# A change to a kernel

A Trainium2 kernel in Tile. Each change is traced through the code before it is run; then its result is given, and at the end why.

## The inputs

From the reference program:

~~~python
D_MODEL = 1024
BATCH = 1
SEQ = 256
DEPTH = 2
CHUNK = 64
Q_BLOCK = 128
HEAD_DIM = 64
D_MIX = D_MODEL
A_HEADS = 6
A_LEFT_CHUNKS = 8
A_REL_MAX = 128
A_NUM_REL = CHUNK + A_REL_MAX
B_HEADS = 5
IDX_HEADS = 8
IDX_DIM = 32
TOPK_MAX = 256
C_HEADS = 5
C_Q_RANK = 384
C_KV_RANK = 256
C_NOPE = 64
C_ROPE = 32
C_V = 64
D_FF = 2816
ROPE_THETA = 10000.0
EPS = 1e-6
NEG = -1e30
A_W = A_HEADS * HEAD_DIM
B_W = B_HEADS * HEAD_DIM
C_W = C_HEADS * C_V
IN_SIZES = (A_W, A_W, A_W, B_W, B_W, B_W, IDX_HEADS * IDX_DIM, IDX_DIM, IDX_HEADS,
            C_Q_RANK, C_KV_RANK, C_ROPE)
D_IN = 3 * A_W + 3 * B_W + IDX_HEADS * IDX_DIM + IDX_DIM + IDX_HEADS + C_Q_RANK + C_KV_RANK + C_ROPE
DEPTH_2 = 1
CTX_LEN = 256
GRID_W = 64
ML_WIDTH = D_MODEL // 2
ML_HEADS = 4
ML_HEAD_DIM = ML_WIDTH // ML_HEADS
ML_CHUNK = 128
GLA_WIDTH = D_MODEL - ML_WIDTH
GLA_HEADS = 4
GLA_DV = GLA_WIDTH // GLA_HEADS
GLA_KEY_WIDTH = GLA_WIDTH // 2
GLA_DK = GLA_KEY_WIDTH // GLA_HEADS
GLA_RANK = 16
def setup_inputs(seed=0):
    out = dict(first_inputs(seed))
    for name, value in second_inputs(seed + 1).items():
        if name != "x":
            out[name + "_2"] = value
    return out
def setup_inputs(seed=0):
    import zlib
    import numpy as np
    out = dict(_drawn_inputs(seed))
    spreads = {}
    factors = {'a_rel_bias': 3.405,
     'c_q_norm': 8.0,
     'c_kv_norm': 6.835,
     'ffn2_norm': 3.423,
     'b_mod_2': 2.813,
     'norm1_g_2': 7.836,
     'ml_norm_g_2': 64.0,
     'gla_alpha_b_2': 7.131,
     'gla_norm_g_2': 21.65,
     'norm2_g_2': 52.08,
     'norm_f_g_2': 8.463,
     'ml_conv_w_2': 6.406}
    for name, (base, spread) in spreads.items():
        noise = np.random.default_rng([zlib.crc32(name.encode()), seed]).standard_normal(out[name].shape)
        drawn = base * np.exp(spread * noise) if base else spread * noise
        out[name] = jnp.asarray(drawn.astype(out[name].dtype))
    for name, factor in factors.items():
        out[name] = (out[name] * factor).astype(out[name].dtype)
    return out
~~~

## The kernel

This version passes the check below. Parts that the changes do not touch are left out, as marked.

~~~python
from contextlib import ExitStack
import numpy as np
import concourse.bass as bass
import concourse.tile as tile
from concourse import mybir
F32 = mybir.dt.float32
F32R = mybir.dt.float32r
I32 = mybir.dt.int32
U32 = mybir.dt.uint32
U8 = mybir.dt.uint8
AF = mybir.ActivationFunctionType
OP = mybir.AluOpType
AX = mybir.AxisListType
D, T, FF = 1024, 256, 2816
KT, FT = D // 128, FF // 128
AH, BH, CH, IH = 6, 5, 5, 8
EPS = 1e-6
NEG = -1e30
LOW = -3e38
def tiles_of(w, cols):
    w = np.asarray(w)
    kt = w.shape[0] // 128
    w = np.concatenate([w, np.zeros((w.shape[0], 1), w.dtype)], axis=1).reshape(kt, 128, -1)
    return w[:, :, np.asarray(cols)].transpose(1, 2, 0, 3)
def span(a, n=128):
    return list(range(a, a + n))
def rows_of(w):
    w = np.asarray(w)
    return w.reshape(-1, 128, w.shape[1]).transpose(1, 0, 2)
def col_of(v):
    return np.asarray(v).reshape(-1, 128).T
OFF = {}
_o = 0
for _n, _s in (("aq", 384), ("ak", 384), ("av", 384), ("bq", 320), ("bk", 320), ("bv", 320), ("iq", 256),
               ("ik", 32), ("iw", 8), ("cq", 384), ("ckv", 256), ("kr", 32)):
    OFF[_n] = _o
    _o += _s
def win_tiles():
    o = OFF
    ik, kr = span(o["ik"], 32), span(o["kr"], 32)
    t0 = ik + ik + kr + ik
# ... lines 42 to 49 stand in the diff
    c, s = np.cos(ang).T, np.sin(ang).T
    n = 128 // d
    return (np.concatenate([c, c] * n, 0).astype(np.float32), np.concatenate([-s, s] * n, 0).astype(np.float32))
# ... lines 53 to 57 left out
def block1_arrays(i):
    f = lambda n: np.asarray(i[n])
    a = {}
    for n in ("ffn1", "ffn2"):
        g, u, d = f(n + "_w_gate"), f(n + "_w_up"), f(n + "_w_down")
        ff = [span(128 * j) for j in range(FT)]
        a[n + "_gu"] = np.stack([
            np.stack([tiles_of(g[l], ff), tiles_of(u[l], ff)], 2).transpose(1, 0, 2, 3, 4).reshape(FT, 128, 2048)
            for l in range(2)])
        a[n + "_d"] = np.stack([
            tiles_of(d[l], [span(128 * m) for m in range(KT)]).transpose(1, 0, 2, 3).reshape(KT, 128, 2, 1408)
            .transpose(0, 2, 1, 3).reshape(2 * KT, 128, 1408) for l in range(2)])
    w = f("w_in")
    wt = win_tiles()
    a["win"] = np.stack([
        np.concatenate([tiles_of(w[l], wt), np.zeros((128, 1, KT, 128), np.float32)], 1)
        .reshape(128, 10, 2048).transpose(1, 0, 2) for l in range(2)])
    av = np.stack([rows_of(w[l][:, OFF["av"]:OFF["av"] + 384]) for l in range(2)])
    bv = np.stack([rows_of(np.concatenate([w[l][:, OFF["bv"]:OFF["bv"] + 320], w[l][:, OFF["iw"]:OFF["iw"] + 8]], 1))
                   for l in range(2)])
    a["win_av"] = av.reshape(2, 128, 2, 4 * 384).transpose(0, 2, 1, 3)
    a["win_bv"] = bv.reshape(2, 128, 2, 4 * 328).transpose(0, 2, 1, 3)
    hq = []
    for h in range(CH):
        c = span(96 * h)
# ... lines 83 to 91 stand in the diff
    ok = np.concatenate([k[:, :128] // 64 <= q // 64, k // 64 <= (q + 128) // 64], 1)
    mask = np.where(ok, np.float32(0), np.float32(NEG)).astype(np.float32)
    rb = f("a_rel_bias")[:, :, np.clip(rel, -63, 128) + 63]
    a["abias"] = np.where(ok, rb, np.float32(NEG)).astype(np.float32).transpose(0, 2, 1, 3)
    a["xT"] = f("x")[0].T.reshape(KT, 128, T).transpose(1, 0, 2).reshape(128, KT * T)
    c64, s64 = rope_table(64)
# ... lines 98 to 107 stand in the diff
               ("gr", 512), ("glr", 32)):
    OFF2[_n] = _o
    _o += _s
# ... lines 111 to 118 left out
                g[32 * d + 16 + r] = glr + 16 * d + r
    return g
def block2_arrays(i):
# ... lines 122 to 128 stand in the diff
    tl += [t("gr", j) for j in range(4)] + [[-1] * 128]
    w = f("w_in")[0]
    a["win2"] = tiles_of(w, tl).reshape(128, 11, 2048).transpose(1, 0, 2)
    a["win2_v"] = np.stack([rows_of(w[:, o[n]:o[n] + 512]).reshape(128, 2, 2048).transpose(1, 0, 2) for n in ("mv", "gv")])
    a["wout2"] = tiles_of(f("w_out")[0], [span(128 * m) for m in range(KT)]).reshape(128, 4, 2048).transpose(1, 0, 2)
    a["wq"] = tiles_of(f("peer_wq")[0], [span(128 * m) for m in range(16)]).reshape(128, 8, 2048).transpose(1, 0, 2)
    a["keysT"] = f("peer_keys")[0].transpose(0, 3, 1, 2).reshape(8, 128, 256)
    a["ut"] = f("peer_u")[0].reshape(128, 64, 2, KT, 128).transpose(1, 4, 2, 3, 0).reshape(64, 128, 2048)
    a["vt"] = f("peer_v")[0].reshape(128, 64, 2048).transpose(1, 0, 2)
    a["ctxT"] = f("ctx")[0].T.reshape(KT, 128, T).transpose(1, 0, 2).reshape(128, KT * T)
# ... lines 139 to 141 left out
    gb = np.append(f("ml_gate_b")[0], np.float32(0))[gate_rows(0, None)].reshape(128, 1)
# ... lines 143 to 151 left out
    outer = [("ident", np.eye(128, dtype=np.float32)),
# ... lines 153 to 155 left out
    parts = [("lr", lr.reshape(128, 512)), ("gb", gb), ("ab", col_of(f("gla_alpha_b")[0])),
# ... lines 157 to 161 left out
class W:
    def __init__(self, k, src, cols, cut):
        self.cut, self.H, self.L = cut, [], []
        for o in range(0, cols, cut):
            n = min(cut, cols - o)
            raw = k.wp.tile([128, 1024], F32, name="raw", tag="raw", bufs=5)
            k.nc.sync.dma_start(raw[:, :n], src[:, o:o + n])
            H = k.wp.tile([128, 1024], F32R, name="wH", tag="wH", bufs=3)
# ... lines 170 to 174 left out
    def at(self, c, n=128):
        i, c = divmod(c, self.cut)
        return self.H[i][:, c:c + n], self.L[i][:, c:c + n]
class K:
# ... lines 179 to 181 left out
    def wchunk(self, src, cols, cut=None):
        return W(self, src, cols, cut or cols // 2)
    def mm3(self, out, w, c, x, k, first, last, skip=False):
        mm = self.nc.tensor.matmul
        (H, L), (xH, xL) = w.at(c), x
        mm(out, H, xH[:, k], start=first, stop=False, skip_group_check=skip)
        mm(out, H, xL[:, k], start=False, stop=False, skip_group_check=skip)
        mm(out, L, xH[:, k], start=False, stop=last, skip_group_check=skip)
    def mm3t(self, out, x, k, t, w, c, n, first, last, pick=lambda v: v):
        mm = self.nc.tensor.matmul
        (H, L), (xH, xL) = w.at(c, n), x
        s = slice(128 * t, 128 * t + 128)
        mm(out, xH[:, k, s], pick(H), start=first, stop=False)
# ... lines 195 to 207 stand in the diff
        a = self.sp.tile([128, n], F32, name="ra", tag="ra", bufs=2)
        v.tensor_scalar(a.bitcast(I32), m.bitcast(I32), 1, None, op0=OP.logical_shift_right)
        v.tensor_scalar(y.bitcast(I32), a.bitcast(I32), -1, 0x5f3759df, op0=OP.mult, op1=OP.add)
        for _ in range(3):
            v.tensor_tensor(a, y, y, op=OP.mult)
            v.scalar_tensor_tensor(a, a, -0.5, m, op0=OP.mult, op1=OP.mult)
# ... lines 214 to 239 stand in the diff
        H = pool.tile([128, kt, T], F32R, name=tag + "H", tag=tag + "H", bufs=1)
        L = pool.tile([128, kt, T], F32R, name=tag + "L", tag=tag + "L", bufs=1)
        for k in range(kt):
            nc.scalar.activation(H[:, k], x[:, k], AF.Copy, scale=g[:, k:k + 1])
            nc.vector.scalar_tensor_tensor(L[:, k], x[:, k], g[:, k:k + 1], H[:, k].bitcast(F32),
                                           op0=OP.mult, op1=OP.subtract)
        return H, L
    def c(self, name, a=None, b=None):
        for seg, t in self.consts:
            if name in seg:
                o, n = seg[name]
                return t[:, o + (a or 0):o + (n if b is None else b)]
    def load_consts(self, pool, i):
        ap = self.ap["cst%d" % i]
# ... lines 254 to 260 stand in the diff
        with self.tc.tile_pool(name="ffn", bufs=1) as fp:
            hH = fp.tile([128, FT, T], F32R, name="hH")
            hL = fp.tile([128, FT, T], F32R, name="hL")
            for j in range(FT):
                w = self.wchunk(self.ap[name + "_gu"][l, j], 2048)
                p = self.bank().rearrange("p (a t) -> p a t", a=2)
                for a in range(2):
                    for k in range(KT):
                        self.mm3(p[:, a], w, (a * KT + k) * 128, xs, k, k == 0, k == KT - 1)
                gu = fp.tile([128, 2, T], F32, name="gu", bufs=2)
                nc.vector.tensor_tensor(gu, p, rb[:, None, :].to_broadcast([128, 2, T]), op=OP.mult)
                s = fp.tile([128, T], F32, name="s", bufs=2)
                nc.scalar.activation(s, gu[:, 0], AF.Silu)
                h = fp.tile([128, T], F32, name="h", bufs=2)
# ... lines 275 to 280 stand in the diff
                    w = self.wchunk(self.ap[name + "_d"][l, 2 * m + half], 1408, 768)
                    for k in range(11):
                        self.mm3(p, w, k * 128, (hH, hL), 11 * half + k, half + k == 0, half * 11 + k == FT - 1)
                nc.vector.scalar_tensor_tensor(x[:, m], p, 0.5, x[:, m], op0=OP.mult, op1=OP.add)
    def rope(self, dst, src, n, tab, rows=slice(0, 128), split=None):
# ... lines 286 to 288 left out
        for a in range(0, n, 2):
            b = min(n, a + 2)
            p = self.bank("at").rearrange("p (a t) -> p a t", a=2)[rows, :b - a]
# ... lines 292 to 294 left out
            bc = lambda v: v[rows, None, :].to_broadcast([hi - lo, b - a, T])
            nc.vector.tensor_tensor(t1, src[rows, a:b], bc(co), op=OP.mult)
            nc.vector.tensor_tensor(t2, p, bc(si), op=OP.mult)
            if split is None:
                nc.vector.tensor_tensor(dst[rows, a:b], t1, t2, op=OP.add)
            else:
# ... lines 301 to 307 stand in the diff
        mx = self.kp.tile([128, 4], F32, name="mx", bufs=4)
        for t, c in ((0, slice(0, 128)), (1, slice(128, 384))):
            nc.vector.tensor_tensor_reduce(out=z[:, c], in0=s[:, c], in1=bias[:, c], scale=1.0, scalar=LOW,
                                           op0=OP.add, op1=OP.max, accum_out=mx[:, t:t + 1])
        nm = self.kp.tile([128, 2], F32, name="nm", bufs=4)
        nc.vector.tensor_scalar(nm, mx[:, :2], -scale, None, op0=OP.mult)
        e = self.kp.tile([128, 384], F32, name="e", bufs=3)
        sm = self.kp.tile([128, 2], F32, name="sm", bufs=4)
        for t, c in ((0, slice(0, 128)), (1, slice(128, 384))):
            nc.scalar.activation(e[:, c], z[:, c], AF.Exp, bias=nm[:, t:t + 1], scale=scale,
                                 accum_out=sm[:, t:t + 1])
        rs = self.kp.tile([128, 2], F32, name="rs", bufs=4)
# ... lines 320 to 326 stand in the diff
        nc.scalar.activation(et, pt[:, :384], AF.Copy)
        nc.tensor.matmul(o, v(0), et[:, :256], start=True, stop=False)
        nc.tensor.matmul(o[:, 128:], v(1), et[:, 256:], start=False, stop=True)
    def mixer(self, l):
        nc, x = self.nc, self.x
        xs = self.split_scaled(x, self.c("g_mix", KT * l, KT * l + KT), KT)
# ... lines 333 to 340 stand in the diff
            for a in range(n):
                for k in range(KT):
                    self.mm3(p[:, a], w, (a * KT + k) * 128, xs, k, k == 0, k == KT - 1)
            return p
        def mul(out, p):
            nc.vector.tensor_tensor(out, p, rb[:, None, :].to_broadcast([128, out.shape[1], T]), op=OP.mult)
        ix = kp.tile([128, 3, T], F32, name="ix")
        cq = kp.tile([128, 3, T], F32, name="cq")
        ckv = kp.tile([128, 2, T], F32, name="ckv")
        bq = kp.tile([128, 2, T], F32, name="bq")
        bk = kp.tile([128, 2, T], F32, name="bk")
        b4 = kp.tile([128, 1, T], F32, name="b4")
        mul(ix[:, 0:2], pair(0))
        p = pair(1)
# ... lines 355 to 358 left out
        kr = kp.tile([128, T], F32, name="kr")
        nc.vector.tensor_copy(kr[64:96], ixr[64:96, 0])
        nc.vector.tensor_copy(ixr[64:96, 0], ixr[32:64, 0])
        def tokmajor(src, n, outw):
            ps = [self.bank() for _ in range(2)]
            for c in range(2):
                w = self.wchunk(self.ap[src][l, c], 4 * n)
                for k in range(4):
                    for t in range(2):
                        self.mm3t(ps[t][:, :n], xs, 4 * c + k, t, w, k * n, n, c + k == 0, c * 4 + k == KT - 1)
            for t in range(2):
                nc.scalar.activation(outw[:, t], ps[t][:, :n], AF.Copy, scale=rc[:, t:t + 1])
        bv = kp.tile([128, 2, 328], F32, name="bv")
# ... lines 372 to 374 left out
        sc = kp.tile([128, 384], F32, name="sc")
        for h in range(IH):
            r = slice(32 * (h % 4), 32 * (h % 4) + 32)
            d = self.bank("at")
# ... lines 379 to 382 left out
            nc.scalar.activation(rl, d[:, :384], AF.Relu, scale=32 ** -0.5)
            for t, c in ((0, slice(0, 128)), (1, slice(128, 384))):
                nc.vector.scalar_tensor_tensor(sc[:, c], rl[:, c], iw[:, t, h:h + 1],
                                               self.c("mask")[:, c] if h == 0 else sc[:, c],
                                               op0=OP.mult, op1=OP.add)
        p = pair(2)
        mul(cq[:, 1:3], p)
# ... lines 390 to 406 stand in the diff
        bkr = kp.tile([128, 2, T], F32, name="bkr")
        self.rope(bqr, bq, 2, "64")
        self.rope(bkr, bk, 2, "64")
        ak = kp.tile([128, 3, T], F32, name="ak")
        aq = kp.tile([128, 3, T], F32, name="aq")
        p = pair(6)
        mul(b4, p[:, 0:1])
        mul(ak[:, 0:1], p[:, 1:2])
        q4 = kp.tile([64, T], F32, name="q4")
        k4 = kp.tile([64, T], F32, name="k4")
        def put(a, t1, t2):
# ... lines 418 to 436 stand in the diff
            for k in range(2):
                self.mm3t(p[:, :320], ks, k, t, wk, k * 640, 640, k == 0, k == 1,
# ... lines 439 to 498 stand in the diff
        a = self.sp.tile([128, KT], F32, name="mA", tag="mA", bufs=2)
        nc.vector.scalar_tensor_tensor(a, sc, 1.0, g, op0=OP.add, op1=OP.mult)
        H = self.bp.tile([128, KT, T], F32R, name="xH", tag="xH", bufs=1)
        L = self.bp.tile([128, KT, T], F32R, name="xL", tag="xL", bufs=1)
        for k in range(KT):
            t = self.kp.tile([128, T], F32, name="mt", tag="mt", bufs=2)
            nc.vector.scalar_tensor_tensor(t, x[:, k], a[:, k:k + 1], rb, op0=OP.mult, op1=OP.mult)
            if dst is None:
                nc.scalar.activation(H[:, k], t, AF.Identity, bias=sh[:, k:k + 1])
                nc.vector.scalar_tensor_tensor(L[:, k], t, sh[:, k:k + 1], H[:, k].bitcast(F32), op0=OP.add,
                                               op1=OP.subtract)
            else:
                nc.scalar.activation(dst[:, k], t, AF.Identity, bias=sh[:, k:k + 1])
                nc.scalar.activation(H[:, k], dst[:, k], AF.Copy)
# ... lines 513 to 525 left out
        nc.scalar.activation(y, p, AF.Copy, scale=cw(1))
# ... lines 527 to 540 left out
        nc.scalar.activation(e, e, AF.Exp, scale=-1.0)
        nc.scalar.activation(e, e, AF.Ln, bias=1.0)
        nc.vector.tensor_tensor(dst, dst, e, op=OP.subtract)
    def side(self, xs, lat):
        nc, kp = self.nc, self.kp
        s = {}
        G = kp.tile([128, T], F32, name="G")
# ... lines 548 to 571 left out
        be = kp.tile([64, 2], F32, name="be")
# ... lines 573 to 576 left out
        ms, Ms = [], []
# ... lines 578 to 592 left out
        at = lambda d, j: (slice(32 * d, 32 * d + 32), slice(128 * (j ^ d), 128 * (j ^ d) + 128))
# ... lines 594 to 605 left out
        ab = kp.tile([128, 2, 64], F32, name="abc")
# ... lines 607 to 665 left out
        for n in range(2):
            ps = [self.bank() for _ in range(2)]
# ... lines 668 to 689 left out
        kt = kp.tile([128, 2, 4, 128], F32, name="kt", tag="C4")
# ... lines 691 to 735 left out
        for a in range(2):
            qs = [self.bank("at").rearrange("p (d c e) -> p d c e", d=2, c=2) for _ in range(2)]
            order = [[(3 - c if d else c) for c in range(4)] for d in range(2)]
# ... lines 739 to 747 left out
            for d in range(2):
                q = lambda c: qs[c % 2][:, d, c // 2]
                if lat:
                    nc.scalar.activation(SS[:, a, d, order[d][0]], self.S[a, d], AF.Copy)
                    for n in range(3):
                        c = order[d][n]
                        nc.vector.scalar_tensor_tensor(SS[:, a, d, order[d][n + 1]], SS[:, a, d, c],
                                                       eb[:, d, a, c:c + 1], q(c), op0=OP.mult, op1=OP.add)
                else:
                    S = self.g2.tile([128, 128], F32, name="S%d%d" % (a, d))
                    self.S[a, d] = S
                    nc.vector.tensor_copy(S, q(order[d][0]))
                    for c in order[d][1:]:
                        nc.vector.scalar_tensor_tensor(S, S, eb[:, d, a, c:c + 1], q(c), op0=OP.mult, op1=OP.add)
# ... lines 762 to 764 left out
    def norm_heads(self, h, dst, g, gate):
        nc, kp = self.nc, self.kp
        ss = kp.tile([128, 2, 4], F32, name="hss", bufs=2)
        for t in range(2):
# ... lines 769 to 775 stand in the diff
                nc.vector.tensor_scalar(h[:, t, n], h[:, t, n], r[:, 4 * t + n:4 * t + n + 1], None, op0=OP.mult)
        for n in range(4):
            q = self.bank("at")
            for t in range(2):
                nc.tensor.transpose(q[:, 128 * t:128 * t + 128], h[:, t, n], self.ident)
            y = kp.tile([128, T], F32, name="hy", bufs=2)
            nc.vector.scalar_tensor_tensor(y, q[:, :T], g[:, n:n + 1], gate[:, n], op0=OP.mult, op1=OP.mult)
            nc.scalar.activation(H[:, n], y, AF.Copy)
            nc.vector.tensor_tensor(L[:, n], y, H[:, n].bitcast(F32), op=OP.subtract)
    def mlstm_out(self, s, dst):
        nc, kp = self.nc, self.kp
# ... lines 787 to 789 left out
        for h in range(4):
# ... lines 791 to 795 left out
            for d in range(2):
# ... lines 797 to 804 left out
                sc = kp.tile([128, 2, 128], F32, name="msc", bufs=3)
# ... lines 806 to 834 left out
        nc, kp = self.nc, self.kp
# ... lines 836 to 893 left out
    def peer(self, dbg):
# ... lines 895 to 899 left out
        with ExitStack() as es:
# ... lines 901 to 903 left out
            G = []
# ... lines 905 to 920 left out
            with tc.tile_pool(name="route", bufs=1) as kp:
# ... lines 922 to 939 left out
                    s = kp.tile([128, 2, 2, 128], F32, name="ps", bufs=2)
# ... lines 941 to 962 left out
            G.append(op2.tile([128, 128 - N0, T], F32, name="G"))
# ... lines 964 to 992 left out
            acc = []
# ... lines 994 to 1012 left out
        with tc.tile_pool(name="end", bufs=1) as kp:
# ... lines 1014 to 1020 left out
            rb, _ = self.stats(x, KT, D)
# ... lines 1022 to 1024 left out
    def choose(self, kp, s, best, ij, i16):
# ... lines 1026 to 1042 left out
        for a in range(2):
            oh = kp.tile([128, 16, 16], F32, name="oh", bufs=2)
            v.tensor_tensor(oh, hlf[:, a, :, None].to_broadcast([128, 16, 16]),
                            i16[:, None, :].to_broadcast([128, 16, 16]), op=OP.is_equal)
            v.tensor_tensor(oh, oh, f16[:, a, None, :].to_broadcast([128, 16, 16]), op=OP.mult)
            v.tensor_reduce(out=ij[a], in_=oh, op=OP.add, axis=AX.X)
    def latents(self, dbg):
        tc, nc, x = self.tc, self.nc, self.x
        g = lambda j: self.mod[:, 8 * j:8 * j + 8, 0]
        gc = lambda j: self.mod[:, 8 * j:8 * j + 8, 1]
        rb, _ = self.stats(x, KT, D)
        for k in range(KT):
            nc.vector.scalar_tensor_tensor(x[:, k], x[:, k], self.c("g_fin", k, k + 1), rb, op0=OP.mult, op1=OP.mult)
        self.C = []
# ... lines 1057 to 1063 stand in the diff
            self.side(xs, False)
        with tc.tile_pool(name="lat", bufs=1) as self.kp:
            xs = self.modnorm(x, self.c("g1"), g(1), g(0))
            s = self.side(xs, True)
            oH = self.bp.tile([128, KT, T], F32R, name="xH", tag="xH", bufs=1)
            oL = self.bp.tile([128, KT, T], F32R, name="xL", tag="xL", bufs=1)
            self.mlstm_out(s, (oH, oL))
            self.gla_out(s, (oH, oL))
            for c in range(4):
                p = self.pair2(self.ap["wout2"][c], (oH, oL))
                for a in range(2):
                    k = 2 * c + a
                    nc.vector.scalar_tensor_tensor(x[:, k], p[:, a], g(2)[:, k:k + 1], x[:, k], op0=OP.mult, op1=OP.add)
        if dbg: nc.sync.dma_start(dbg[6], x)
        nc.sync.dma_start(self.xd, x)
        with tc.tile_pool(name="h2", bufs=1) as self.kp:
            self.h2 = self.modnorm(x, self.c("g2"), g(4), g(3))
    def run(self, dbg, part=None):
        tc, nc = self.tc, self.nc
        with ExitStack() as es:
            self.sp = es.enter_context(tc.tile_pool(name="s", bufs=1))
# ... lines 1085 to 1117 stand in the diff
        seg[n] = (o, v.shape[1])
# ... lines 1119 to 1129 stand in the diff
def kernel(**inputs):
    import concourse.bacc as bacc
    from concourse.bass_utils import run_bass_kernel_spmd
    arrays, segs = all_arrays(inputs)
    nc = bacc.Bacc("TRN2", target_bir_lowering=False, num_devices=1)
    ap = {n: nc.dram_tensor(n, v.shape, mybir.dt.from_np(v.dtype), kind="ExternalInput").ap() for n, v in arrays.items()}
# ... lines 1136 to 1139 left out
    y = r.results[0]["out"].reshape(128, KT, T).transpose(2, 1, 0).reshape(1, T, D)
    return np.ascontiguousarray(y)
~~~

## The check

Each version is built for the chip and then run in the instruction-level simulator with its race detector on. The run must end, and the outputs must be finite and agree with the reference within bounds. A version can fail by a data race, a semaphore race, a deadlock, NaN or inf, wrong values, a read of memory that it has not written, or a refusal by the build. The simulator fills memory that was never written with NaN and refuses most reads of bytes that still belong to an earlier tile. Tile gives a tile its slot at its first write; tiles of one tag take their slots in the order in which the code first writes them, while other ready work may be reordered; a deadlock over slots is found when the kernel is built.

## Change 1, to the kernel above

~~~diff
--- before.py
+++ after.py
@@ -42,8 +42,8 @@
     b4 = span(o["bq"] + 256, 64) + span(o["bk"] + 256, 64)
     return [t0, span(o["iq"]), span(o["iq"] + 128), span(o["cq"]), span(o["cq"] + 128), span(o["cq"] + 256),
             span(o["ckv"]), span(o["ckv"] + 128), span(o["bq"]), span(o["bq"] + 128), span(o["bk"]),
-            span(o["bk"] + 128), b4, span(o["ak"]), span(o["ak"] + 128), span(o["ak"] + 256),
-            span(o["aq"]), span(o["aq"] + 128), span(o["aq"] + 256)]
+            span(o["bk"] + 128), b4, span(o["ak"]), span(o["aq"]), span(o["ak"] + 128), span(o["aq"] + 128),
+            span(o["ak"] + 256), span(o["aq"] + 256)]
 def rope_table(d):
     inv = np.float32(10000.0) ** (-np.arange(0, d, 2, dtype=np.float32) / np.float32(d))
     ang = np.arange(T, dtype=np.float32)[:, None] * inv.astype(np.float32)[None, :]
@@ -83,9 +83,12 @@
         hq.append([v if v < 480 else -1 for v in c])
     a["uq"] = np.stack([tiles_of(f("c_w_uq")[l], hq).reshape(128, 1920) for l in range(2)])
     a["ukv"] = np.stack([rows_of(f("c_w_ukv")[l]).reshape(128, 1280) for l in range(2)])
-    a["wout"] = np.stack([
-        tiles_of(f("w_out")[l], [span(128 * m) for m in range(KT)]).reshape(128, 4, 2048).transpose(1, 0, 2)
-        for l in range(2)])
+    wo = []
+    for l in range(2):
+        t = tiles_of(f("w_out")[l], [span(128 * m) for m in range(KT)])
+        wo.append(np.concatenate([t[:, :6, 3:].reshape(128, -1), t[:, :6, :3].reshape(128, -1),
+                                  t[:, 6:, 3:].reshape(128, -1), t[:, 6:, :3].reshape(128, -1)], 1))
+    a["wout"] = np.stack(wo)
     q = np.arange(128)[:, None]
     k = np.arange(256)[None, :]
     rel = np.concatenate([q - k[:, :128], q + 128 - k], 1)
@@ -98,10 +101,10 @@
     c32, s32 = rope_table(32)
     parts = [("cos64", c64), ("sin64", s64), ("cos32", c32), ("sin32", s32), ("sw64", swap_matrix(64)),
              ("sw32", swap_matrix(32)), ("mask", mask),
-             ("g_ffn1", col_of(f("ffn1_norm"))), ("g_mix", col_of(f("mix_norm"))),
-             ("g_ffn2", col_of(f("ffn2_norm"))), ("g_cq", col_of(f("c_q_norm"))),
-             ("g_ckv", col_of(f("c_kv_norm"))), ("g_fin", col_of(f("final_norm")))]
-    return a, parts
+             ("g_cq", col_of(f("c_q_norm"))), ("g_ckv", col_of(f("c_kv_norm")))]
+    gains = [("g_ffn1", col_of(f("ffn1_norm"))), ("g_mix", col_of(f("mix_norm"))),
+             ("g_ffn2", col_of(f("ffn2_norm"))), ("g_fin", col_of(f("final_norm")))]
+    return a, gains, parts
 OFF2 = {}
 _o = 0
 for _n, _s in (("mq", 512), ("mk", 512), ("mv", 512), ("mo", 512), ("mg", 16), ("gq", 256), ("gk", 256), ("gv", 512),
@@ -122,7 +125,7 @@
     f = lambda n: np.asarray(i[n + "_2"])
     o = OFF2
     a = {}
-    a["wmod"] = (rows_of(f("w_mod")[0]).reshape(128, 4, 2, 12, 512).transpose(3, 1, 0, 2, 4).reshape(12, 4, 128, 1024))
+    a["wmod"] = f("w_mod")[0].reshape(KT, 128, 6 * D)
     t = lambda n, j: span(o[n] + 128 * j)
     tl = [gate_rows(o["mg"], o["glr"]), t("gk", 0), t("gk", 1)] + [t("mk", j) for j in range(4)]
     tl += [t("gq", 0), t("gq", 1)] + [t("mq", j) for j in range(4)] + [t("mo", j) for j in range(4)]
@@ -195,13 +198,7 @@
         mm(out, xH[:, k, s], pick(L), start=False, stop=False)
         mm(out, xL[:, k, s], pick(H), start=False, stop=last)
     def bank(self, name="mm"):
-        return self.ps.tile([128, 512], F32, name=name, tag=name, bufs=4)
-    def rsqrt(self, ss, n, dim):
-        nc = self.nc
-        v = nc.vector
-        m = self.sp.tile([128, n], F32, name="rm", tag="rm", bufs=2)
-        v.tensor_scalar(m, ss, 1.0 / dim, EPS, op0=OP.mult, op1=OP.add)
-        return self.rsqrt_of(m, n)
+        return self.ps.tile([128, 512], F32, name=name, tag=name, bufs=self.banks[name])
     def rsqrt_of(self, m, n):
         v = self.nc.vector
         y = self.sp.tile([128, n], F32, name="ry", tag="ry", bufs=2)
@@ -214,26 +211,36 @@
             v.scalar_tensor_tensor(y, a, 1.5, y, op0=OP.add, op1=OP.mult)
         return y
     def stats(self, x, kt, dim, tag="rb"):
+        return self.stats_many(((x, kt, dim, tag),))[0]
+    def stats_many(self, items):
         nc = self.nc
-        sq = self.qp.tile([128, KT, T], F32, name="sq", tag="sq", bufs=1)
-        nc.scalar.activation(sq[:, :kt], x[:, :kt], AF.Square)
-        n = kt
-        while n > 1:
-            h = n // 2
-            nc.vector.tensor_tensor(sq[:, :h], sq[:, :h], sq[:, n - h:n], op=OP.add)
-            n -= h
-        p = self.bank("at")
-        for t in range(2):
-            nc.tensor.matmul(p[:, t:t + 1], sq[:, 0, 128 * t:128 * t + 128], self.ones[:, :1], start=True, stop=True)
-        r = self.rsqrt(p[:, :2], 2, dim)
-        rc = self.sp.tile([128, 2], F32, name=tag + "c", tag=tag + "c", bufs=1)
-        nc.vector.tensor_copy(rc, r)
-        q = self.bank("at")
-        for t in range(2):
-            nc.tensor.transpose(q[:, 128 * t:128 * t + 128], rc[:, t:t + 1].to_broadcast([128, 128]), self.ident)
-        rb = (self.bp if tag == "rb" else self.kp).tile([128, T], F32, name=tag, tag=tag, bufs=1)
-        nc.scalar.activation(rb, q[:, :T], AF.Copy)
-        return rb, rc
+        n = len(items)
+        m = self.sp.tile([128, 2 * n], F32, name="rm", tag="rm", bufs=2)
+        for i, (x, kt, dim, tag) in enumerate(items):
+            sq = self.qp.tile([128, KT, T], F32, name="sq", tag="sq", bufs=1)
+            for a in range(0, kt, 2):
+                b = min(kt, a + 2)
+                nc.scalar.activation(sq[:, a:b], x[:, a:b], AF.Square)
+                if a:
+                    nc.vector.tensor_tensor(sq[:, :b - a], sq[:, :b - a], sq[:, a:b], op=OP.add)
+            nc.vector.tensor_tensor(sq[:, 0], sq[:, 0], sq[:, 1], op=OP.add)
+            p = self.bank("at")
+            for t in range(2):
+                nc.tensor.matmul(p[:, t:t + 1], sq[:, 0, 128 * t:128 * t + 128], self.ones[:, :1], start=True, stop=True)
+            nc.vector.tensor_scalar(m[:, 2 * i:2 * i + 2], p[:, :2], 1.0 / dim, EPS, op0=OP.mult, op1=OP.add)
+        r = self.rsqrt_of(m, 2 * n)
+        out = []
+        for i, (x, kt, dim, tag) in enumerate(items):
+            pool = self.bp if tag == "rb" else self.kp
+            rc = pool.tile([128, 2], F32, name=tag + "c", tag=tag + "c", bufs=1)
+            nc.vector.tensor_copy(rc, r[:, 2 * i:2 * i + 2])
+            q = self.bank("at")
+            for t in range(2):
+                nc.tensor.transpose(q[:, 128 * t:128 * t + 128], rc[:, t:t + 1].to_broadcast([128, 128]), self.ident)
+            rb = pool.tile([128, T], F32, name=tag, tag=tag, bufs=1)
+            nc.scalar.activation(rb, q[:, :T], AF.Copy)
+            out.append((rb, rc))
+        return out
     def split_scaled(self, x, g, kt, tag="x"):
         nc = self.nc
         pool = self.bp if tag == "x" else self.kp
@@ -254,7 +261,7 @@
         t = pool.tile([128, ap.shape[1]], F32, name="cst%d" % i)
         self.nc.sync.dma_start(t, ap)
         self.consts.append((self.segs[i], t))
-    def ffn(self, name, l):
+    def ffn(self, name, l, side=iter(())):
         nc, x = self.nc, self.x
         xs = self.split_scaled(x, self.c("g_" + name, KT * l, KT * l + KT), KT)
         rb, _ = self.stats(x, KT, D)
@@ -275,6 +282,7 @@
                 nc.vector.tensor_tensor(h, s, gu[:, 1], op=OP.mult)
                 nc.scalar.activation(hH[:, j], h, AF.Copy)
                 nc.vector.tensor_tensor(hL[:, j], h, hH[:, j].bitcast(F32), op=OP.subtract)
+                next(side, None)
             for m in range(KT):
                 p = self.bank()[:, :T]
                 for half in range(2):
@@ -301,7 +309,7 @@
                 split(a, t1, t2)
     def head(self, q, k, bias, scale, v, o):
         nc = self.nc
-        s = self.bank()
+        s = self.bank("s")
         nc.tensor.matmul(s[:, :128], q[:, :128], k[:, :128], start=True, stop=True)
         nc.tensor.matmul(s[:, 128:384], q[:, 128:], k, start=True, stop=True)
         z = self.kp.tile([128, 384], F32, name="z", bufs=2)
@@ -320,7 +328,7 @@
         nc.vector.reciprocal(rs, sm)
         for t, c in ((0, slice(0, 128)), (1, slice(128, 384))):
             nc.vector.tensor_scalar(e[:, c], e[:, c], rs[:, t:t + 1], None, op0=OP.mult)
-        pt = self.bank("at")
+        pt = self.bank("pt")
         for a in range(3):
             nc.tensor.transpose(pt[:, 128 * a:128 * a + 128], e[:, 128 * a:128 * a + 128], self.ident)
         et = self.kp.tile([128, 384], F32, name="et", bufs=3)
@@ -333,8 +341,6 @@
         rb, rc = self.stats(x, KT, D)
         kp = self.kp
         bc2 = rb[:, None, :].to_broadcast([128, 2, T])
-        ab = kp.tile([128, AH, 384], F32, name="ab")
-        nc.sync.dma_start(ab, self.ap["abias"][l])
         def pair(c, n=2):
             w = self.wchunk(self.ap["win"][l, c][:, :1024 * n], 1024 * n)
             p = self.bank().rearrange("p (a t) -> p a t", a=2)
@@ -390,17 +396,10 @@
         p = pair(3)
         mul(ckv, p)
         qs = self.split_scaled(cq, self.c("g_cq", 3 * l, 3 * l + 3), 3, "cq")
-        rq, _ = self.stats(cq, 3, 384, "rq")
         ks = self.split_scaled(ckv, self.c("g_ckv", 2 * l, 2 * l + 2), 2, "ck")
-        rk, rkc = self.stats(ckv, 2, 256, "rk")
-        m8 = kp.tile([128, 8], F32, name="m8", bufs=4)
-        for c in (slice(0, 128), slice(128, 384)):
-            for r in range(8):
-                m8 = kp.tile([128, 8], F32, name="m8", bufs=4)
-                nc.vector.max(out=m8, in_=sc[:, c])
-                nc.vector.match_replace(out=sc[:, c], in_to_replace=m8, in_values=sc[:, c], imm_value=LOW)
-        bm = kp.tile([128, 384], F32, name="bm")
-        nc.vector.tensor_scalar(bm, sc, LOW, NEG, op0=OP.not_equal, op1=OP.mult)
+        (rq, _), (rk, rkc) = self.stats_many(((cq, 3, 384, "rq"), (ckv, 2, 256, "rk")))
+        ab = kp.tile([128, AH, 384], F32, name="ab")
+        nc.sync.dma_start(ab, self.ap["abias"][l])
         mul(bq, pair(4))
         mul(bk, pair(5))
         bqr = kp.tile([128, 2, T], F32, name="bqr")
@@ -418,19 +417,25 @@
             nc.vector.tensor_tensor(q4, t1[0:64, 0], t2[0:64, 0], op=OP.add)
             nc.vector.tensor_tensor(k4, t1[64:128, 0], t2[64:128, 0], op=OP.add)
         self.rope(None, b4, 1, "64", split=put)
-        wq = self.wchunk(self.ap["uq"][l], 1920, 1024)
-        wk = self.wchunk(self.ap["ukv"][l], 1280)
         qc = kp.tile([128, CH, T], F32, name="qc")
         kc = kp.tile([128, CH, T], F32, name="kc")
-        for h in range(CH):
+        w = self.wchunk(self.ap["uq"][l], 1920, 1024)
+        for h in range(0, CH, 2):
+            n = min(2, CH - h)
             p = self.bank().rearrange("p (a t) -> p a t", a=2)
-            for k in range(3):
-                self.mm3(p[:, 0], wq, (h * 3 + k) * 128, qs, k, k == 0, k == 2)
-            for k in range(2):
-                self.mm3(p[:, 1], wk, k * 640 + h * 128, ks, k, k == 0, k == 1)
-            nc.vector.tensor_tensor(qc[:96, h], p[:96, 0], rq[:96], op=OP.mult)
-            nc.vector.tensor_tensor(kc[:64, h], p[:64, 1], rk[:64], op=OP.mult)
-            nc.gpsimd.tensor_copy(kc[64:96, h], kr[64:96])
+            for a in range(n):
+                for k in range(3):
+                    self.mm3(p[:, a], w, ((h + a) * 3 + k) * 128, qs, k, k == 0, k == 2)
+            nc.vector.tensor_tensor(qc[:96, h:h + n], p[:96, :n], rq[:96, None, :].to_broadcast([96, n, T]), op=OP.mult)
+        wk = self.wchunk(self.ap["ukv"][l], 1280)
+        for h in range(0, CH, 2):
+            n = min(2, CH - h)
+            p = self.bank().rearrange("p (a t) -> p a t", a=2)
+            for a in range(n):
+                for k in range(2):
+                    self.mm3(p[:, a], wk, k * 640 + (h + a) * 128, ks, k, k == 0, k == 1)
+            nc.vector.tensor_tensor(kc[:64, h:h + n], p[:64, :n], rk[:64, None, :].to_broadcast([64, n, T]), op=OP.mult)
+        nc.gpsimd.tensor_copy(kc[64:96], kr[64:96, None, :].to_broadcast([32, CH, T]))
         vc = kp.tile([128, 2, 320], F32, name="vc")
         for t in range(2):
             p = self.bank()
@@ -439,60 +444,88 @@
                           lambda v: v.rearrange("p (h e) -> p h e", h=CH)[:, :, 64:])
             nc.scalar.activation(vc[:, t], p[:, :320], AF.Copy, scale=rkc[:, t:t + 1])
         self.rope(qc, qc, CH, "32", rows=slice(64, 96))
-        av = kp.tile([128, 2, 384], F32, name="av")
-        tokmajor("win_av", 384, av)
-        mul(ak[:, 1:3], pair(7))
-        p = pair(8)
-        nc.vector.scalar_tensor_tensor(aq[:, 0:2], p, 0.125, rb[:, None, :].to_broadcast([128, 2, T]),
-                                       op0=OP.mult, op1=OP.mult)
-        p = pair(9, 1)
-        nc.vector.scalar_tensor_tensor(aq[:, 2], p[:, 0], 0.125, rb, op0=OP.mult, op1=OP.mult)
+        for c in (slice(0, 128), slice(128, 384)):
+            for r in range(8):
+                m8 = kp.tile([128, 8], F32, name="m8", bufs=4)
+                nc.vector.max(out=m8, in_=sc[:, c])
+                nc.vector.match_replace(out=sc[:, c], in_to_replace=m8, in_values=sc[:, c], imm_value=LOW)
+        bm = kp.tile([128, 384], F32, name="bm")
+        nc.vector.tensor_scalar(bm, sc, LOW, NEG, op0=OP.not_equal, op1=OP.mult)
         oH = kp.tile([128, KT, T], F32R, name="oH")
         oL = kp.tile([128, KT, T], F32R, name="oL")
-        heads = []
-        for h in range(AH):
-            r = slice(64 * (h % 2), 64 * (h % 2) + 64)
-            heads.append((aq[r, h // 2], ak[r, h // 2], ab[:, h], 1.0,
-                          lambda t, h=h: av[:, t, 64 * h:64 * h + 64]))
+        out = {}
+        def attend(h, q, k, bias, scale, v):
+            m = h // 2
+            if m not in out:
+                out[m] = self.bank("o")[:, :T]
+            o = out[m]
+            self.head(q, k, bias, scale, v, o[64 * (h % 2):64 * (h % 2) + 64])
+            out[m, h % 2] = True
+            if (m, 1 - h % 2) in out:
+                nc.scalar.activation(oH[:, m], o, AF.Copy)
+                nc.vector.tensor_tensor(oL[:, m], o, oH[:, m].bitcast(F32), op=OP.subtract)
+        for h in (1, 2, 3, 4):
+            attend(11 + h, qc[:96, h], kc[:96, h], self.c("mask"), 96 ** -0.5,
+                   lambda t, h=h: vc[:, t, 64 * h:64 * h + 64])
         for h in range(BH):
             r = slice(64 * (h % 2), 64 * (h % 2) + 64)
             q, k = (bqr[r, h // 2], bkr[r, h // 2]) if h < 4 else (q4, k4)
-            heads.append((q, k, bm, 0.125, lambda t, h=h: bv[:, t, 64 * h:64 * h + 64]))
-        for h in range(CH):
-            heads.append((qc[:96, h], kc[:96, h], self.c("mask"), 96 ** -0.5,
-                          lambda t, h=h: vc[:, t, 64 * h:64 * h + 64]))
-        for m in (3, 4, 5, 6, 7, 0, 1, 2):
-            o = self.bank("at")[:, :T]
-            for s in range(2):
-                q, k, bias, scale, v = heads[2 * m + s]
-                self.head(q, k, bias, scale, v, o[64 * s:64 * s + 64])
-            nc.scalar.activation(oH[:, m], o, AF.Copy)
-            nc.vector.tensor_tensor(oL[:, m], o, oH[:, m].bitcast(F32), op=OP.subtract)
-        order = (3, 4, 5, 6, 7, 0, 1, 2)
-        for c in range(4):
-            w = self.wchunk(self.ap["wout"][l, c], 2048)
-            p = self.bank().rearrange("p (a t) -> p a t", a=2)
-            for a in range(2):
-                for n, k in enumerate(order):
-                    self.mm3(p[:, a], w, (a * KT + k) * 128, (oH, oL), k, n == 0, n == KT - 1)
-            nc.vector.tensor_tensor(x[:, 2 * c:2 * c + 2], p, x[:, 2 * c:2 * c + 2], op=OP.add)
-    def modulation(self, n0, n1):
+            attend(6 + h, q, k, bm, 0.125, lambda t, h=h: bv[:, t, 64 * h:64 * h + 64])
+        attend(11, qc[:96, 0], kc[:96, 0], self.c("mask"), 96 ** -0.5, lambda t: vc[:, t, :64])
+        av = kp.tile([128, 2, 384], F32, name="av")
+        tokmajor("win_av", 384, av)
+        def qkA(j, p):
+            nc.vector.scalar_tensor_tensor(aq[:, j], p, 0.125, rb, op0=OP.mult, op1=OP.mult)
+        def headsA(j):
+            for h in (2 * j, 2 * j + 1):
+                r = slice(64 * (h % 2), 64 * (h % 2) + 64)
+                attend(h, aq[r, j], ak[r, j], ab[:, h], 1.0, lambda t: av[:, t, 64 * h:64 * h + 64])
+        p = pair(7)
+        qkA(0, p[:, 0])
+        mul(ak[:, 1:2], p[:, 1:2])
+        headsA(0)
+        p = pair(8)
+        qkA(1, p[:, 0])
+        mul(ak[:, 2:3], p[:, 1:2])
+        headsA(1)
+        qkA(2, pair(9, 1)[:, 0])
+        headsA(2)
+        w = self.wchunk(self.ap["wout"][l], 8192, 1024)
+        at = 0
+        for ms, ks in (((0, 1, 2, 3, 4, 5), (3, 4, 5, 6, 7)), ((0, 1, 2, 3, 4, 5), (0, 1, 2)),
+                       ((6, 7), (3, 4, 5, 6, 7)), ((6, 7), (0, 1, 2))):
+            for m in ms:
+                if m % 2 == 0 and 3 in ks:
+                    out["w", m // 2] = self.bank("mm" if m < 4 else "at").rearrange("p (a t) -> p a t", a=2)
+                p = out["w", m // 2]
+                for k in ks:
+                    self.mm3(p[:, m % 2], w, at, (oH, oL), k, k == 3 and m % 2 == 0, k == 2, skip=True)
+                    at += 128
+                if 0 in ks:
+                    nc.vector.tensor_tensor(x[:, m], p[:, m % 2], x[:, m], op=OP.add)
+    def modulation(self, pool):
         nc = self.nc
-        for n in range(n0, n1):
-            p = self.bank()
-            for h in range(4):
+        for n in range(6):
+            sides = 2 if n < 2 else 1
+            acc = [pool.tile([128, D], F32, name="macc%d" % i) for i in range(sides)]
+            for k in range(KT):
                 raw = self.wp.tile([128, 1024], F32, name="raw", tag="raw", bufs=5)
-                nc.sync.dma_start(raw, self.ap["wmod"][n, h])
-                for k in range(2):
-                    nc.tensor.matmul(p[:2], self.cv[:, 2 * h + k], raw[:, 512 * k:512 * k + 512], start=h + k == 0,
-                                     stop=2 * h + k == 7)
-            row = self.kp.tile([2, 512], F32, name="mrow", tag="mrow", bufs=1)
-            nc.scalar.activation(row, p[:2], AF.Copy)
+                nc.sync.dma_start(raw, self.ap["wmod"][k, :, D * n:D * n + D])
+                for i in range(sides):
+                    if k == 0:
+                        nc.vector.tensor_scalar(acc[i], raw, self.cv[:, k, i:i + 1], None, op0=OP.mult)
+                    else:
+                        nc.vector.scalar_tensor_tensor(acc[i], raw, self.cv[:, k, i:i + 1], acc[i], op0=OP.mult,
+                                                       op1=OP.add)
+                yield
             q = self.bank("at")
-            for j in range(4):
-                nc.tensor.transpose(q[:, 2 * j:2 * j + 2], row[:, 128 * j:128 * j + 128], self.ident[:2, :2])
-            nc.vector.tensor_tensor(self.mod[:, 4 * n:4 * n + 4], q[:, :8].rearrange("p (j c) -> p j c", c=2),
-                                    self.c("bmod", 4 * n, 4 * n + 4)[:, :, None].to_broadcast([128, 4, 2]), op=OP.add)
+            for i in range(sides):
+                for j in range(KT):
+                    nc.tensor.matmul(q[:, KT * i + j:KT * i + j + 1], acc[i][:, 128 * j:128 * j + 128],
+                                     self.ones[:, :1], start=True, stop=True)
+            for i in range(sides):
+                nc.vector.tensor_tensor(self.mod[:, KT * n:KT * n + KT, i], q[:, KT * i:KT * i + KT],
+                                        self.c("bmod", KT * n, KT * n + KT), op=OP.add)
     def modnorm(self, x, g, sc, sh, dst=None):
         nc = self.nc
         rb, _ = self.stats(x, KT, D)
@@ -769,7 +802,9 @@
             for n in range(4):
                 sq = kp.tile([128, 128], F32, name="hsq", bufs=2)
                 nc.scalar.activation(sq, h[:, t, n], AF.Square, accum_out=ss[:, t, n:n + 1])
-        r = self.rsqrt(ss.rearrange("p t h -> p (t h)"), 8, 128)
+        m = kp.tile([128, 8], F32, name="hm8", bufs=2)
+        nc.vector.tensor_scalar(m, ss.rearrange("p t h -> p (t h)"), 1.0 / 128, EPS, op0=OP.mult, op1=OP.add)
+        r = self.rsqrt_of(m, 8)
         H, L = dst
         for t in range(2):
             for n in range(4):
@@ -1057,7 +1092,6 @@
         self.nid = self.g2.tile([64, 64], F32, name="nid")
         nc.vector.tensor_scalar(self.nid, self.ident[:64, :64], -1.0, None, op0=OP.mult)
         with tc.tile_pool(name="ctx", bufs=1) as self.kp:
-            self.modulation(0, 12)
             cx = self.kp.tile([128, KT, T], F32, name="cx")
             nc.sync.dma_start(cx, self.ap["ctxT"])
             xs = self.modnorm(cx, self.c("g1"), gc(1), gc(0))
@@ -1085,33 +1119,42 @@
             self.bp = es.enter_context(tc.tile_pool(name="b", bufs=1))
             self.wp = es.enter_context(tc.tile_pool(name="w", bufs=1))
             dp = es.enter_context(tc.tile_pool(name="d", bufs=1, space=bass.MemoryType.DRAM))
-            self.ps = es.enter_context(tc.tile_pool(name="ps", bufs=1, space=bass.MemoryType.PSUM))
             self.xd = dp.tile([128, KT, T], F32, name="xd")
             self.ones = self.sp.tile([128, 128], F32, name="ones")
             nc.vector.memset(self.ones, 1.0)
             with tc.tile_pool(name="g", bufs=1) as gp, tc.tile_pool(name="q", bufs=1) as self.qp:
                 self.x = gp.tile([128, KT, T], F32, name="x")
-                nc.sync.dma_start(self.x, self.ap["xT"])
-                self.load_consts(gp, 1)
                 self.load_consts(self.sp, 0)
+                for k in range(0, KT, 2):
+                    nc.sync.dma_start(self.x[:, k:k + 2], self.ap["xT"][:, T * k:T * k + 2 * T])
                 self.ident = self.c("ident")
                 self.cv = gp.tile([128, KT, 2], F32, name="cvs")
                 nc.scalar.activation(self.cv, self.c("cv").rearrange("p (k c) -> p k c", c=2), AF.Silu)
                 self.mod = self.sp.tile([128, 48, 2], F32, name="mod")
-                for l in range(2 if part != 2 else 0):
-                    self.ffn("ffn1", l)
-                    if dbg: nc.sync.dma_start(dbg[3 * l], self.x)
-                    with tc.tile_pool(name="mix", bufs=1) as self.kp:
-                        self.mixer(l)
-                    if dbg: nc.sync.dma_start(dbg[3 * l + 1], self.x)
-                    self.ffn("ffn2", l)
-                    if dbg: nc.sync.dma_start(dbg[3 * l + 2], self.x)
+                side = self.modulation(gp)
+                self.banks = {"mm": 2, "at": 2, "s": 2, "pt": 1, "o": 1}
+                with tc.tile_pool(name="ps", bufs=1, space=bass.MemoryType.PSUM) as self.ps:
+                    for l in range(2 if part != 2 else 0):
+                        self.ffn("ffn1", l, side)
+                        if dbg: nc.sync.dma_start(dbg[3 * l], self.x)
+                        if l == 0:
+                            self.load_consts(gp, 1)
+                        with tc.tile_pool(name="mix", bufs=1) as self.kp:
+                            self.mixer(l)
+                        if dbg: nc.sync.dma_start(dbg[3 * l + 1], self.x)
+                        self.ffn("ffn2", l, side)
+                        if dbg: nc.sync.dma_start(dbg[3 * l + 2], self.x)
+                    for _ in side:
+                        pass
                 if part == 1:
                     return
-                with tc.tile_pool(name="g2", bufs=1) as self.g2:
+                self.banks = {"mm": 4, "at": 4}
+                with tc.tile_pool(name="g2", bufs=1) as self.g2, \
+                        tc.tile_pool(name="ps1", bufs=1, space=bass.MemoryType.PSUM) as self.ps:
                     self.load_consts(self.g2, 2)
                     self.latents(dbg)
-            self.peer(dbg)
+            with tc.tile_pool(name="ps2", bufs=1, space=bass.MemoryType.PSUM) as self.ps:
+                self.peer(dbg)
 def pack(parts):
     seg, o = {}, 0
     for n, v in parts:
@@ -1119,11 +1162,11 @@
         o += v.shape[1]
     return np.concatenate([np.asarray(v) for _, v in parts], axis=1), seg
 def all_arrays(i):
-    a, one = block1_arrays(i)
+    a, gains, one = block1_arrays(i)
     b, outer, two = block2_arrays(i)
     a.update(b)
     segs = []
-    for n, parts in enumerate((outer, one, two)):
+    for n, parts in enumerate((gains + outer, one, two)):
         a["cst%d" % n], seg = pack(parts)
         segs.append(seg)
     return {k: np.ascontiguousarray(v) for k, v in a.items()}, segs
~~~

### Trace

1. Hunks in order.
- `win_tiles`: tiles 13..18 become ak0, aq0, ak1, aq1, ak2, aq2.
- `wout`: host layout becomes one [128, 8192] row in four groups.
- Gains move from `cst1` to `cst0`; `cst1` loads after the first `ffn1`.
- `wmod`: reshaped to [8, 128, 6144].
- `bank`: `bufs=self.banks[name]`; `rsqrt` removed.
- `stats_many`: pairwise squares in "sq", shared `m` ("rm"), `rc` moves to `bp` or `kp`.
- `ffn`: `next(side, None)` once per j.
- `head`: tags "s" and "pt".
- `mixer`: `ab` load moved, `qc` and `kc` in separate loops, top-k later, `attend` with tag "o", new output projection with `skip=True`.
- `modulation`: a generator with tiles `macc0`, `macc1` in `gp`, tag "raw", bank "at".
- `norm_heads`: `hm8` in place of `rsqrt`.
- `run`: PSUM pools `ps` (mm 2, at 2, s 2, pt 1, o 1), `ps1`, `ps2` (4 + 4).

2. PSUM count. `ps` holds 2+2+2+1+1 = 8 banks; `ps1` and `ps2` hold 8 each, and the three pools are open one after another. The space fits.

3. Does tag "o" with one slot suffice? `out[m] = self.bank("o")` is allocated on the first head of pair m. Its last readers are the `oH`/`oL` lines, which are traced only when both halves are done.
- `attend(12)`: m=6 opens. `attend(13)` closes it.
- `attend(14)`, `attend(15)`: m=7 opens and closes.
- `attend(6)`, `attend(7)`: m=3. `attend(8)`, `attend(9)`: m=4.
- B head h=4 is `attend(10)`: m=5 opens. The next line, `attend(11, ...)`, closes it.
- `headsA(0..2)`: m=0, 1, 2, each closed within its call.

One tile is open at any time. The keys `(m, 0/1)` and `("w", n)` do not collide with the integer keys. The `headsA` lambda reads `h` late, but `head` calls it within the same trip. No slot cycle arises.

4. Head numbering. A heads are 0..5, B heads 6..10, C heads 11..15, with `m = h // 2` and half `h % 2`. This equals the old `heads[2 * m + s]`. C head 0 uses `vc[:, t, :64]`, as required.

5. Do A's q and k match the new tile order? `pair(c)` covers tiles 2c and 2c+1.
- `pair(6)` is tiles 12, 13 = b4, ak0: `mul(ak[:, 0:1], p[:, 1:2])` is right.
- `pair(7)` is tiles 14, 15 = aq0, ak1: `qkA(0, p[:, 0])`, `ak[:, 1:2]`.
- `pair(8)` is aq1, ak2. `pair(9, 1)` is tile 18 = aq2.

`headsA(j)` reads `ak[r, j]` and `aq[r, j]`, both written before it.

6. Output projection, banks. Group one (ms 0..5, ks 3..7) allocates for m=0 "mm", m=2 "mm", m=4 "at". That fills both "mm" slots and one "at" slot. Group three takes the second "at" for m=6. Earlier holders of these tags (`pair(8)`, `pair(9)`, rope) have been read by then. No third live tile is requested.

7. Output projection, accumulation. `first` is `k == 3 and m % 2 == 0`. The Trainium skill, "PSUM — Partial Sum Buffer", states that a start matmul clears the written-bits of the whole bank on its quadrants, and that a second group on disjoint columns may then go without start and overwrite.
- m=0, k=3: start clears the bank, all 128 partitions, and writes columns 0..255.
- m=1, k=3: bits of columns 256..511 are clear, so the first matmul overwrites and the rest add.
- Group two adds k=0,1,2 to each half with no new start; `stop` falls on k=2.

VectorE reads `p[:, 0]` while m=1 still has matmuls into the same bank; Tile's bank tracking serialises that pair of engines. Each `x[:, m]` is added once, under `0 in ks`.

8. Weight offsets. `t` is [128, m, k, col]. The groups hold 6·5, 6·3, 2·5, 2·3 = 64 tiles = 8192 columns, m outer and k inner, which is the order in which `at` advances. With `cut` 1024 no 128-column tile straddles chunks. The eight chunks pass through three "wH" slots and are consumed in rising order; chunk i+3 needs only the matmuls of chunk i. Chunks 0..2 cover group one and need `oH[:, 3..7]`, written earlier. Chunk 3 holds the first tiles of group two and needs `oH[:, 0..2]`, which depend on chunks of `pair(9)`, first written earlier. No cycle forms.

9. `uq` and `ukv`. `uq` has chunks of 1024 and 896; offsets `((h + a) * 3 + k) * 128` end at 14·128. `ukv` has two chunks of 640, with offset `k * 640 + (h+a) * 128`. Each start in half a=1 comes after group a=0 has stopped, so only bits are cleared and the data stays. The GpSimd copy reads `kr[64:96]`, SBUF to SBUF, written by VectorE earlier, and writes `kc[64:96]` for all five heads.

10. `stats_many`.
- kt=8: a=0 writes sq[0:2]; a=2, 4, 6 add into sq[0:2]; then sq0 += sq1.
- kt=3: a=2, b=3 adds sq[2] into sq[0]; then sq1 is added.
- kt=2: only the final add.

All read columns are written. The second "sq" tile waits on the matmuls of the first. `m` is [128, 4] and filled before `rsqrt_of`. `rc` in `bp` serves `tokmajor("win_av")` before the next `stats`.

11. `modulation`, counts. It yields 6·8 = 48 times. `ffn1` l=0 gives 22 calls, `ffn2` l=0 another 22, `ffn1` l=1 four more for the last yields, and call 49 runs the final reduction. The "at" banks come from `ps`, and the drain loop sits inside that pool. After 22 calls n=2 has k=0..5 done, and `macc0` stays live across the mixer in `gp`. Each `raw` is consumed before its `yield`. `macc0` of n+1 waits for the ones-matmuls of n, traced earlier.

12. `modulation`, values. `acc[p, col]` sums `cv[p, k, i] * w[128k + p, 1024n + col]` over k, and the ones-matmul sums over p into `q[:, 8i + j]`. This lands in `mod[:, 8n + j, i]`, which matches `g(j)`. Both operands are F32. Side 1 is written only for n<2, that is `mod[:, 0:16, 1]`; the printed reads are `gc(1)` and `gc(0)`. The use of `mod` in `peer` is left out.

13. Constants. `g_ffn1`, `g_mix`, `g_ffn2`, `g_fin` are in `cst0`, loaded first. `cv` and `ident` are read before `cst1` or `cst2` load; `ident` is printed in `outer`. The lines placing `cv` and `bmod` are left out; `cv` was read before `cst2` in the old code as well. `bmod` is first read at call 9 of `ffn1`, when only `cst0` is loaded, so it must sit in `outer`; the printed lines do not settle this. `mask`, the rope tables, `g_cq` and `g_ckv` are read in the mixer, after `load_consts(gp, 1)`.

14. SBUF. `gp` gains 2·4096 = 8192 bytes per partition and stays open through `latents`; `mrow` (2048 bytes) goes. Most of those pools are left out, so the total cannot be formed.

15. Slots elsewhere. `tokmajor` holds two "mm" banks, exactly the two slots, and the preceding `p` has been read in the printed case (`vc`). The lines before the `win_bv` call are left out. `head` uses one "s" and one "pt" tile at a time. `sc` is complete before the moved top-k, and `bm` precedes the B heads.

16. Weighing. No printed line yields a certain fault. Open risks, in the order they would be met, all at the build: the home of `bmod`, the 8 KiB growth of `gp`, and slot use in unprinted lines with two "mm" banks. The riskiest new access is the odd-m accumulation without start, closed by `k == 3 and m % 2 == 0`, issued first in each bank. The forecast is a pass.

Verdict before the run: it passes the check (chance of passing: 66 in 100).

### Result

The version passed the check.

## Why change 1 passed

A near version deadlocked:

~~~text
DeadlockException: Deadlock detected!
Tile wH_3286 (needed by I-3288, InstActivation from kernel.py::174) is waiting for a slot of tag 'wH' (without tag= or offset=, a tile's tag is its name) of pool 'w' (bufs=3); all of that tag's slots are held by wH_3268, wH_3274, wH_3280.
Tile mm_3330 (needed by I-3331, InstMatmult from kernel.py::190) is waiting for a slot of tag 'mm' (without tag= or offset=, a tile's tag is its name) of pool 'ps' (bufs=2); all of that tag's slots are held by mm_3292, mm_3311.
[cut]
~~~

From that version to this one:

~~~diff
--- before.py
+++ after.py
@@ -418,17 +418,23 @@
             nc.vector.tensor_tensor(k4, t1[64:128, 0], t2[64:128, 0], op=OP.add)
         self.rope(None, b4, 1, "64", split=put)
-        wq = self.wchunk(self.ap["uq"][l], 1920, 1024)
-        wk = self.wchunk(self.ap["ukv"][l], 1280)
         qc = kp.tile([128, CH, T], F32, name="qc")
         kc = kp.tile([128, CH, T], F32, name="kc")
-        for h in range(CH):
+        w = self.wchunk(self.ap["uq"][l], 1920, 1024)
+        for h in range(0, CH, 2):
+            n = min(2, CH - h)
             p = self.bank().rearrange("p (a t) -> p a t", a=2)
-            for k in range(3):
-                self.mm3(p[:, 0], wq, (h * 3 + k) * 128, qs, k, k == 0, k == 2)
-            for k in range(2):
-                self.mm3(p[:, 1], wk, k * 640 + h * 128, ks, k, k == 0, k == 1)
-            nc.vector.tensor_tensor(qc[:96, h], p[:96, 0], rq[:96], op=OP.mult)
-            nc.vector.tensor_tensor(kc[:64, h], p[:64, 1], rk[:64], op=OP.mult)
-            nc.gpsimd.tensor_copy(kc[64:96, h], kr[64:96])
+            for a in range(n):
+                for k in range(3):
+                    self.mm3(p[:, a], w, ((h + a) * 3 + k) * 128, qs, k, k == 0, k == 2)
+            nc.vector.tensor_tensor(qc[:96, h:h + n], p[:96, :n], rq[:96, None, :].to_broadcast([96, n, T]), op=OP.mult)
+        wk = self.wchunk(self.ap["ukv"][l], 1280)
+        for h in range(0, CH, 2):
+            n = min(2, CH - h)
+            p = self.bank().rearrange("p (a t) -> p a t", a=2)
+            for a in range(n):
+                for k in range(2):
+                    self.mm3(p[:, a], wk, k * 640 + (h + a) * 128, ks, k, k == 0, k == 1)
+            nc.vector.tensor_tensor(kc[:64, h:h + n], p[:64, :n], rk[:64, None, :].to_broadcast([64, n, T]), op=OP.mult)
+        nc.gpsimd.tensor_copy(kc[64:96], kr[64:96, None, :].to_broadcast([32, CH, T]))
         vc = kp.tile([128, 2, 320], F32, name="vc")
         for t in range(2):
~~~

The tightest place is the `uq`/`ukv` projection, where "wH" has `bufs=3` and "mm" drops from 4 slots to 2. The deciding rule comes from the code and the message: a tile keeps its slot until its last reader has run.

The near version created `wq` (chunks of 1024 and 896) and `wk` (640 and 640) up front, four "wH" tiles for three slots. The fourth, likely `wH_3286`, waits for the first `wq` chunk, whose last readers are the k=0,1 matmuls of h=2 (tiles 6 and 7). These need a third "mm" bank, likely `mm_3330`. The banks of h=0 and h=1, likely `mm_3292` and `mm_3311`, are freed only by the `kc[:64, h]` multiply, which needs the fourth chunk at k=1. Tile found the cycle while building, so no program existed. The same lines stand in the original kernel, where `bufs=4` gave h=2 its bank.

Here `wk = self.wchunk(self.ap["ukv"][l], 1280)` follows the whole `qc` loop. A `qc` bank holds only q matmuls and is freed by its multiply with `rq`, without any `ukv` chunk. Head 2 lands in the second bank and frees the first `uq` chunk, so the second `ukv` chunk gets its slot. A chip run is not run.

The trace in hindsight. The slot counts of steps 3, 6 and 15 and the PSUM argument of step 7 hold, but the trace missed the tightest risk. Step 9 checked the `uq`/`ukv` offsets and never counted four "wH" chunks against three slots and two "mm" banks; step 16 placed slot risk in unprinted lines. Step 8 is false in "Chunks 0..2 cover group one": they hold 24 of its 30 tiles, and chunk 3 holds the other 6 plus 2 of group two. Those 2 are m=0, k=0 and k=1, so the step is also wrong that chunk 3 needs `oH[:, 0..2]` and thereby `pair(9)`; `oH[:, 2]` is first needed in chunk 4. Steps 12 to 15 rested on left-out lines. The pass settles that `bmod` is loaded in time, that the 8192 extra bytes fit, and that two "mm" slots suffice.

To carry over. When a change lowers `bufs` on a PSUM tag, recount each loop where one bank is fed from several weight chunks sharing a slot tag. Check that the chunk waiting for a slot is not needed to free the bank that the slot holder's last reader needs.
